# A change to a kernel

A Trainium2 kernel in raw Bass. Each change is traced through the code before it is run; then its result is given, and at the end why.

## The inputs

From the reference program:

~~~python
D_MODEL = 2048
BATCH = 1
SEQ = 256
DEPTH = 1
CHUNK = 64
PLE_DIM = 256
ATT_HEAD_DIM = 64
ATT_HEADS = D_MODEL // ATT_HEAD_DIM
ATT_KV_HEADS = ATT_HEADS // 8
WINDOW = 128
WIN_CHUNKS = WINDOW // CHUNK
ROPE_THETA = 10000.0
ATT_WIDTH = ATT_HEADS * ATT_HEAD_DIM
ATT_KV_WIDTH = ATT_KV_HEADS * ATT_HEAD_DIM
DN_KEY_DIM = 128
DN_VAL_DIM = 128
DN_HEADS = D_MODEL // DN_VAL_DIM
DN_QK_WIDTH = DN_HEADS * DN_KEY_DIM
DN_V_WIDTH = DN_HEADS * DN_VAL_DIM
DN_CONV_CH = 2 * DN_QK_WIDTH + DN_V_WIDTH
CONV_WIDTH = 4
D_FF = ((8 * D_MODEL + 3 * 256 - 1) // (3 * 256)) * 256
IN_SPLITS = (ATT_WIDTH, ATT_KV_WIDTH, ATT_KV_WIDTH, DN_QK_WIDTH, DN_QK_WIDTH, DN_V_WIDTH,
             DN_V_WIDTH, DN_HEADS, DN_HEADS, D_MODEL, D_MODEL)
IN_IS_VALUE = (False, False, True, False, False, True, False, False, False, False, False)
IN_WIDTH = sum(IN_SPLITS)
LN_EPS = 1e-5
RMS_EPS = 1e-6
L2_EPS = 1e-6
DEEPNORM_ALPHA = (2.0 * DEPTH) ** 0.25
~~~

The reference program's inputs, by name, type and shape:

~~~text
x: float32 [1, 256, 2048]
p: float32 [1, 1, 256, 256]
w_in: float32 [1, 2048, 14880]
b_in: float32 [1, 14880]
att_sinks: float32 [1, 32]
dn_conv_w: float32 [1, 4, 6144]
dn_a_log: float32 [1, 16]
dn_dt_bias: float32 [1, 16]
dn_norm_g: float32 [1, 128]
w_br_att: float32 [1, 2048, 2048]
w_br_dn: float32 [1, 2048, 2048]
w_out: float32 [1, 2048, 2048]
ln_mix_g: float32 [1, 2048]
ln_mix_b: float32 [1, 2048]
w_ffn_gate: float32 [1, 2048, 5632]
w_ffn_up: float32 [1, 2048, 5632]
w_ffn_down: float32 [1, 5632, 2048]
w_ple_gate: float32 [1, 2048, 2048]
b_ple_gate: float32 [1, 2048]
w_ple_proj: float32 [1, 256, 2048]
ln_ffn_g: float32 [1, 2048]
ln_ffn_b: float32 [1, 2048]
~~~

## The kernel

This version passes the check below. Parts that the changes do not touch are left out, as marked.

~~~python
from contextlib import ExitStack
import numpy as np
import concourse.bass as bass
from concourse import mybir
F32 = mybir.dt.float32
F32R = mybir.dt.float32r
ALU = mybir.AluOpType
ACT = mybir.ActivationFunctionType
AX = mybir.AxisListType
ds = bass.ds
P = 128
T = 256
TT = T // P
D = 2048
KT = D // P
CH = 64
NCH = T // CH
HEADS = 16
PAIRS = HEADS // 2
ATT_HEADS, HD, KV = 32, 64, 4
# ... lines 21 to 30 left out
AQ, AK, AV = 0, 2048, 2304
DQ, DK, DV, DZ = 2560, 4608, 6656, 8704
DB, GA, GB = 10752, 10784, 12832
# ... lines 34 to 45 left out
LEAD = 6
LEVELS = (1, 2, 4, 8, 16, 32)
C_IDENT, C_CUM, C_CAUSAL, C_ONES = 0, 128, 256, 384
C_NEGM = 512
C_NEGMT = C_NEGM + 128 * len(LEVELS)
C_COS = C_NEGMT + 128 * len(LEVELS)
C_SIN = C_COS + TT * 32
C_PREV = C_SIN + TT * 32
C_KEEP = C_PREV + PAIRS
C_SAME, C_SEL0, C_SEL1 = C_KEEP, C_KEEP + 128, C_KEEP + 256
# ... lines 56 to 64 stand in the diff
    return ONCE_OF[name][1] if name in ONCE_OF else v
SERIES = {"tanh": (0, 4), "a_level": (1, 5), "inverse": (0, 5), "inverse_t": (0, 6),
          "y_prod": (1, 5), "y_out": (1, 5), "x_prod": (1, 4), "xt_prod": (1, 5), "v_prod": (0, 4), "v_out": (0, 4),
          "o_prod": (0, 4), "rhs": (1, 3), "state": (0, 3), "ks_prod": (1, 3)}
def nth(name, n, p):
    first, count = SERIES[name]
    return count * p + n - first + 1
def constants():
# ... lines 73 to 76 left out
    c[:, C_IDENT:C_IDENT + P] = i == j
    c[:, C_CUM:C_CUM + P] = same & (i <= j)
    c[:, C_CAUSAL:C_CAUSAL + P] = np.where(same & (j <= i), 0.0, BIG)
# ... lines 80 to 95 left out
class Pos:
    def __init__(self, q, per=0, i=0):
        self.q, self.dyn = q, per * i
    def val(self, n, k=1):
        return (self.q + n) * k + self.dyn * k
    def slot(self, n):
        return (self.q + n) % RING
    def raw(self, n):
        u = (self.q + n) // 4
        return u % RAW, 16 * (u // RAW + 1) + self.dyn
def build(nc, A, out):
    ctx = ExitStack()
    with ctx:
        at = [nc.sbuf_base + (-nc.sbuf_base) % 32]
        def place(name, shape, dtype=F32, where=None):
            size = 4
            for n in shape[1:]:
                size *= n
            size += -size % 32
            top = at if where is None else where
            if size >= 1024:
                top[0] += -top[0] % 512
            off = top[0]
            top[0] += size
            assert off + size <= nc.sbuf_usable_end, (name, off, size)
            return nc.alloc_sbuf_tensor_at(name, shape, dtype, offset=off)
# ... lines 122 to 126 left out
        xh = place("xh", [P, KT, T], F32R)
        xl = place("xl", [P, KT, T], F32R)
# ... lines 129 to 131 left out
        qb_at = at[0]
        qbuf = place("qbuf", [P, PAIRS, 512])
# ... lines 134 to 136 left out
        cst = place("cst", [P, C_KEEP])
        bcol = place("bcol", [P, 97])
        cw = place("cw", [P, 4, 48])
        graw = place("graw", [P, TT, HEADS])
        gcol = place("gcol", [P, TT, HEADS])
        beta = place("beta", [P, TT, HEADS])
        bhalf = place("bhalf", [P, TT, HEADS])
        nbeg = place("nbeg", [P, TT, HEADS])
# ... lines 145 to 152 left out
        vall = place("vall", [P, PAIRS, 2, HD])
# ... lines 154 to 171 left out
        QK = place("QK", [P, 4, P])
        QKT = place("QKT", [P, 4, P])
        bv = place("bv", [P, 4, P])
        kd = place("kd", [P, 4, P])
        S = place("S", [P, 2, P])
# ... lines 177 to 179 left out
        pTE = place("pTE", [P, 512], where=o)
        pTO = place("pTO", [P, 512], where=o)
# ... lines 182 to 186 left out
        vS = place("vS", [P, 2, HD])
        sm = place("sm", [P, 8, 8])
        o = [odn_at]
        xrow = place("xrow", [P, TT, D], where=o)
        o = [ws_at]
        rowsA = place("rowsA", [P, 3, P], where=o)
        biasq = place("biasq", [P, 2560], where=o)
        krow = place("krow", [P, TT, 512], where=o)
# ... lines 195 to 208 stand in the diff
        gt = place("gt", [P, 2, 2, T], where=o)
        yt = place("yt", [P, 2, 2, T], where=o)
        o = [qb_at]
        merged = place("merged", [P, KT, T], where=o)
        o = [qb_at]
        res = place("res", [P, TT, D], where=o)
        hid_at = o[0]
        hh = place("hh", [P, FT, T], F32R, where=o)
        hl = place("hl", [P, FT, T], F32R, where=o)
        ff = place("ff", [P, 2, 2, T], where=o)
        o = [ws_at]
        lng = place("lng", [P, D], where=o)
        lnb = place("lnb", [P, D], where=o)
        pb = place("pb", [P, D], where=o)
        pg = place("pg", [P, 2, TT, 512], where=o)
        lns = place("lns", [P, TT, 32], where=o)
# ... lines 225 to 227 left out
        dense = ctx.enter_context(nc.psum_tensor("dense", [P, 4, 512], F32))
        C = ctx.enter_context(nc.psum_tensor("chain", [P, 4, 512], F32))
        sems = {}
        def sem(name):
            name = ONCE_OF[name][0] if name in ONCE_OF else name
            if name not in sems:
                sems[name] = ctx.enter_context(nc.semaphore(name))
            return sems[name]
# ... lines 236 to 250 left out
        def att_cols(b):
            return qbuf[:, 2 * (b // 2):2 * (b // 2) + 2, :].rearrange("p t (u c) -> p u t c", u=4)[
                :, 2 * (b % 2):2 * (b % 2) + 2]
        lnst_of = {1: lns, 2: lnst}
        w_in = A["w_in"][0]
# ... lines 256 to 258 left out
        @block.sync
        def _(sp):
            def load(pos, u, src, shape=(8, 256)):
                n = 4 * u
                slot, val = pos.raw(n)
                if (pos.q + n) // 4 >= RAW:
                    sp.wait_ge(sem("lo_ready"), pos.val(n - 4 * RAW + 4))
                dst = raw[:, slot, :shape[0] * shape[1]].rearrange("p (k n) -> p k n", k=shape[0])
# ... lines 267 to 277 stand in the diff
                        load(Pos(16 + 16 * e, 32, m), j,
                             rows_unit(w_in, 4 * j, ds(1024 * m + 512 * e, 512)), (4, 512))
            sp.wait_ge(sem("rows_out"), 1)
            v4 = vall[:].rearrange("p (g t) n d -> p g t n d", g=KV)
            kr = krow[:, :, 256:512].rearrange("p t (g d) -> p t g d", g=KV)
            sp.dma_start(v4[0:64, :, 1, 0, :], kr[64:128, 0, :, :]).then_inc(sem("v_moved"), 16)
            sp.dma_start(v4[64:128, :, 0, 0, :], kr[0:64, 0, :, :]).then_inc(sem("v_moved"), 16)
            sp.dma_start(v4[64:128, :, 1, 0, :], kr[0:64, 1, :, :]).then_inc(sem("v_moved"), 16)
            with sp.Fori(0, PAIRS) as i:
                for s, off in enumerate((DQ, DK, DV, DZ)):
                    for h in range(2):
                        load(Pos(4 * U_LOOP, 32, i), 2 * s + h, unit_cols(w_in, h, ds(off + 256 * i, 256)))
            for off, w, base in ((GA, A["w_br_att"][0], U_YA), (GB, A["w_br_dn"][0], U_YD)):
                with sp.Fori(0, 8) as j:
                    for h in range(2):
                        load(Pos(4 * base, 16, j), h, unit_cols(w_in, h, ds(32 * (8 * j + off // 32), 256)))
# ... lines 294 to 307 left out
            with sp.Fori(0, FF // 256) as f:
                for g, w in enumerate((A["w_ffn_gate"][0], A["w_ffn_up"][0])):
                    for h in range(2):
                        load(Pos(4 * U_FFN, 16, f), 2 * g + h, unit_cols(w, h, ds(256 * f, 256)))
            for c in range(4):
                for j in range(FT // 4):
                    load(Pos(4 * U_DOWN), (FT // 4) * c + j,
                         rows_unit(A["w_ffn_down"][0], 4 * j, slice(512 * c, 512 * c + 512)), (4, 512))
            for n in range(2 * TT):
                t, c = n // 2, slice(1024 * (n % 2), 1024 * (n % 2) + 1024)
                sp.wait_ge(sem("out_rows"), n + 1)
                sp.dma_start(out[0][t * P:(t + 1) * P, c], res[:, t, c]).then_inc(sem("stored"), 16)
            sp.wait_ge(sem("stored"), 16 * 2 * TT)
        @block.gpsimd
        def _(pool):
            pool.memset(kTall[:].rearrange("p (g t) n -> p g t n", t=TT)[:, :, 0, 0:64], 0.0).then_inc(sem("k_zero"), 1)
# ... lines 324 to 331 stand in the diff
            pool.dma_start(rowsA[0:64, 0, :], rows(b_in[DQ:DB])).then_inc(sem("rows_in"), 16)
            pool.dma_start(rowsA[64:96, 0, :], rows(b_in[GA:GB + D])).then_inc(sem("rows_in"), 16)
            pool.dma_start(rowsA[96:97, 0, :], A["dn_norm_g"][0:1]).then_inc(sem("rows_in"), 16)
            taps = A["dn_conv_w"][0].rearrange("j (t p) -> (j t) p", p=P)
            pool.dma_start(rowsA[:, 1, :], taps[0:128]).then_inc(sem("rows_in"), 16)
            pool.dma_start(rowsA[0:64, 2, :], taps[128:192]).then_inc(sem("rows_in"), 16)
            pool.dma_start(cst2[:], A["consts"][:, C_KEEP:C_END]).then_inc(sem("cst2_in"), 16)
            pool.dma_start(prow[:], A["p"][0, 0].rearrange("(t p) n -> p t n", p=P)).then_inc(sem("p_in"), 16)
            pool.dma_start(sinkraw[:], A["att_sinks"][0].partition_broadcast(P)).then_inc(sem("sink_in"), 16)
            with pool.Fori(0, PAIRS) as p:
# ... lines 342 to 347 left out
            pool.dma_start(res[:], A["x"][0].rearrange("(t p) n -> p t n", p=P)).then_inc(sem("res_in"), 16)
            pool.dma_start(lng[:], A["ln_mix_g"][0].partition_broadcast(P)).then_inc(sem("ln1_in"), 16)
            pool.dma_start(lnb[:], A["ln_mix_b"][0].partition_broadcast(P)).then_inc(sem("ln1_in"), 16)
            pool.dma_start(pb[:], A["b_ple_gate"][0].partition_broadcast(P)).then_inc(sem("pb_in"), 16)
            pool.wait_ge(sem("quarter_done"), 4 * U_DOWN)
            pool.dma_start(lng2[:], A["ln_ffn_g"][0].partition_broadcast(P)).then_inc(sem("ln2_in"), 16)
            pool.dma_start(lnb2[:], A["ln_ffn_b"][0].partition_broadcast(P)).then_inc(sem("ln2_in"), 16)
        @block.tensor
        def _(pe):
            def cols_quarter(pos, n, j, bank, mh, ml):
                pe.wait_ge(sem("lo_ready"), pos.val(n + 1))
                s = pos.slot(n)
                for kk in range(2):
                    k = 2 * j + kk
                    for f in range(2):
                        wh = hi[:, s, kk * 256 + f * P:kk * 256 + f * P + P]
                        wl = lo[:, s, kk * 256 + f * P:kk * 256 + f * P + P]
                        o = dense[:, bank + f, 0:T]
                        pe.matmul(o, wh, mh[:, k, :], start=(k == 0), stop=False)
                        pe.matmul(o, wh, ml[:, k, :], start=False, stop=False)
                        mm = pe.matmul(o, wl, mh[:, k, :], start=False, stop=(k == KT - 1))
                mm.then_inc(sem("quarter_done"), 1)
            def rows_quarter(pos, n, k, nk, bank, sh, sl):
                pe.wait_ge(sem("lo_ready"), pos.val(n + 1))
                s = pos.slot(n)
                for t in range(TT):
                    o = dense[:, bank + t, :]
                    ah, al = sh[:, k, t * P:t * P + P], sl[:, k, t * P:t * P + P]
                    pe.matmul(o, ah, hi[:, s, :], start=(k == 0), stop=False)
# ... lines 377 to 387 stand in the diff
                    for t in range(TT):
# ... lines 389 to 404 stand in the diff
            pe.transpose(C[:, 2, 0:64], rowsA[0:64, 2, :], cst[0:64, C_IDENT:C_IDENT + 64])
            pe.wait_ge(sem("p_in"), 16)
            for k in range(2):
# ... lines 408 to 418 stand in the diff
                pe.matmul(C[:, 0, 32 + 16 * t:48 + 16 * t], cst2[:, 0:P], r, start=True, stop=True)
                for b in range(2):
                    c = 2 * t + b
# ... lines 422 to 434 stand in the diff
                    tr = pe.transpose(C[:, 1 + g // 2, (2 * (g % 2) + t) * P:(2 * (g % 2) + t) * P + P],
                                      krot[:, t, g].rearrange("p a d -> p (a d)"), ident)
            tr.then_inc(sem("k_cols"), 1)
            def blk(m, x):
                return m[:, x, :]
            def norms(p):
                pe.wait_ge(sem("sqk"), p + 1)
                pe.matmul(C[:, 0, :], ones, flat(kh[:]), start=True, stop=True).then_inc(sem("ss_k"), 1)
# ... lines 443 to 446 left out
            def v_to_rows(p):
                pe.wait_ge(sem("silv"), p + 1)
                for h in range(2):
                    for t in range(TT):
                        tr = pe.transpose(C[:, 3, (2 * h + t) * P:(2 * h + t) * P + P], cv[:, h, t * P:t * P + P], ident)
                tr.then_inc(sem("v_rows"), 1)
            def kk_qk(p):
                pe.wait_ge(sem("khat"), p + 1)
                for x in range(4):
                    c = slice((x % 2) * P, (x % 2) * P + P)
                    mm = pe.matmul(C[:, 0, x * P:x * P + P], kh[:, x // 2, c], kh[:, x // 2, c], start=True, stop=True)
                mm.then_inc(sem("KK"), 1)
                pe.wait_ge(sem("qhat"), p + 1)
                for x in range(4):
                    c = slice((x % 2) * P, (x % 2) * P + P)
                    mm = pe.matmul(C[:, 1, x * P:x * P + P], qh[:, x // 2, c], kh[:, x // 2, c], start=True, stop=True)
                mm.then_inc(sem("QKp"), 1)
            def k_to_rows(p):
                pe.wait_ge(sem("bv"), p + 1)
                for h in range(2):
                    for t in range(TT):
                        tr = pe.transpose(C[:, 3, (2 * h + t) * P:(2 * h + t) * P + P], kh[:, h, t * P:t * P + P], ident)
                tr.then_inc(sem("k_rows"), 1)
            def turn_masks(p):
                pe.wait_ge(sem("A"), p + 1)
                for x in range(4):
                    tr = pe.transpose(C[:, 0, x * P:x * P + P], Am[:, x, :], ident)
                tr.then_inc(sem("A_t"), 1)
                pe.wait_ge(sem("QKm"), p + 1)
                for x in range(4):
                    tr = pe.transpose(C[:, 1, x * P:x * P + P], QK[:, x, :], ident)
                tr.then_inc(sem("QK_t"), 1)
            def inv_y(p, n):
                pe.wait_ge(sem("a_level"), nth("a_level", n, p))
                pe.wait_ge(sem("inverse"), nth("inverse", n - 1, p))
                for x in range(4):
                    mm = pe.matmul(C[:, 2, x * P:x * P + P], (tmp, tmu)[n % 2][:, x, :], Tm[:, x, :], start=True, stop=True)
                mm.then_inc(sem("y_prod"), 1)
            def inv_x(p, n):
                pe.wait_ge(sem("y_out"), nth("y_out", n, p))
                pe.wait_ge(sem("inverse_t"), nth("inverse_t", n - 1, p))
                if n < 5:
                    for x in range(4):
                        mm = pe.matmul(C[:, 0, x * P:x * P + P], Um[:, x, :], Ym[:, x, :], start=True, stop=True)
                    mm.then_inc(sem("x_prod"), 1)
                for x in range(4):
                    mm = pe.matmul(C[:, 1, x * P:x * P + P], Ym[:, x, :], Um[:, x, :], start=True, stop=True)
                mm.then_inc(sem("xt_prod"), 1)
            def scan_ks(p, c):
                b, R = c % 2, slice(CH * (c % 2), CH * (c % 2) + CH)
                pe.wait_ge(sem("state"), nth("state", c - 1, p))
                for h in range(2):
                    mm = pe.matmul(C[R, 1, h * P:h * P + P], kh[:, h, CH * c:CH * c + CH], S[:, h, :], start=True, stop=True)
                mm.then_inc(sem("ks_prod"), 1)
            def scan_v(p, c):
                R = slice(CH * (c % 2), CH * (c % 2) + CH)
# ... lines 503 to 506 left out
                for h in range(2):
                    x = 2 * h + c // 2
                    mm = pe.matmul(C[R, 2, h * P:h * P + P], Um[:, x, CH * (c % 2):CH * (c % 2) + CH],
                                   bv[:, x, :] if c == 0 else rr[:, h, :], start=True, stop=True)
                mm.then_inc(sem("v_prod"), 1)
            def scan_o(p, c, att):
# ... lines 513 to 518 left out
                for h in range(2):
# ... lines 520 to 523 left out
                    mm = pe.matmul(o, vn[R, h, :], QKT[R, x, CH * b:CH * b + CH], start=(c == 0), stop=True)
                if c < 3:
                    for h in range(2):
                        x = 2 * h + c // 2
                        mm = pe.matmul(C[:, 0, h * P:h * P + P], kd[R, x, :], vn[R, h, :], start=True, stop=True)
# ... lines 529 to 532 left out
            def att_q(i, chain):
# ... lines 534 to 536 left out
                for u in range(4):
                    tr = pe.transpose(C[:, 3, u * P:u * P + P], qr[:].rearrange("p h d -> p (h d)")[:, u * P:u * P + P], ident)
                tr.then_inc(sem("q_cols"), 1)
            def att_scores(i, n, b):
# ... lines 541 to 546 left out
                R = slice(64 * b, 64 * b + 64)
                for j in range(2):
                    r = 2 * b + j
                    mm = pe.matmul(C[:, 3, r * P:r * P + P], qT[R, n, 2 * j:2 * j + 2, :].rearrange("p a c -> p (a c)"),
                                   kS[R, CH * n:CH * n + P], start=True, stop=True)
                mm.then_inc(sem(f"sc{n}{b}"), 1)
            def att_turn(i, n):
# ... lines 554 to 557 left out
                for r in range(4):
                    tr = pe.transpose(C[:, 3, r * P:r * P + P], m[:, r, :], ident)
                tr.then_inc(sem(f"pt{n}"), 1)
            def att_pv(i):
                pe.wait_ge(sem("pTO"), i + 1)
                for n in range(2):
                    m = pTE if n == 0 else pTO
                    for b in range(2):
                        mm = pe.matmul(C[64 * b:64 * b + 64, 3, n * T:n * T + T], vS[:, n, :], m[:, b * T:b * T + T],
# ... lines 567 to 657 left out
            def p_product(pos):
                for n in range(4):
                    pe.wait_ge(sem("lo_ready"), pos.val(n + 1))
                    s = pos.slot(n)
                    for t in range(TT):
# ... lines 663 to 666 left out
                        mm = pe.matmul(o, a, lo[:, s, :], start=False, stop=(n >= 2))
                    mm.then_inc(sem("quarter_done"), 1)
            p_product(Pos(4 * U_PLE))
            for b in range(8):
# ... lines 671 to 674 left out
                for k in range(2):
                    for t in range(TT):
                        tr = pe.transpose(dense[:, b % 4, (2 * k + t) * P:(2 * k + t) * P + P],
# ... lines 678 to 698 left out
            for c in range(4):
# ... lines 700 to 705 left out
                for k in range(FT):
                    if c == 0:
                        pe.wait_ge(sem("hid_lo"), k // 2 + 1)
                    rows_quarter(Pos(4 * U_DOWN), FT * c + k, k, FT, 2 * ((c + 1) % 2), hh, hl)
        @block.scalar
        def _(act):
            def split(pos, n):
                slot, val = pos.raw(n)
                if (pos.q + n) % 4 == 0:
                    act.wait_ge(sem(f"raw_in{slot}"), val)
                if pos.q + n >= RING:
                    act.wait_ge(sem("quarter_done"), pos.val(n - RING + 1))
# ... lines 718 to 748 stand in the diff
            act.activation(dall[:].rearrange("p c h -> p (c h)"), C[:, 0, 64:128], ACT.Exp).then_inc(sem("dall"), 1)
            act.wait_ge(sem("k_cols"), due("k_cols"))
            act.wait_ge(sem("k_zero"), 1)
            for g in range(KV):
                c0 = (g % 2) * T
                act.activation(kTall[:, 2 * g, 64:192], C[:, 1 + g // 2, c0:c0 + 128],
                               ACT.Copy).then_inc(sem("kT_out"), 1)
                act.activation(kTall[:, 2 * g + 1, :], C[:, 1 + g // 2, c0 + 64:c0 + 256],
                               ACT.Copy).then_inc(sem("kT_out"), 1)
            def pad_in(i, s):
                for f in range(2):
                    if f == 0:
                        act.wait_ge(sem("quarter_done"), 4 * U_LOOP + 8 * (s + 1) + 32 * i)
# ... lines 762 to 765 left out
                        else:
                            act.wait_ge(sem("pad_zero"), due("pad_zero"))
# ... lines 768 to 782 left out
            def chain_k(k, p):
                if k == 0:
                    act.wait_ge(sem("quarter_done"), 4 * U_LOOP + 32 + 32 * p)
# ... lines 786 to 815 left out
                elif k in (15, 18, 21, 24):
                    c = (k - 15) // 3
                    R = slice(CH * (c % 2), CH * (c % 2) + CH)
# ... lines 819 to 821 left out
                    if c == 3:
                        act.wait_ge(sem("o_prod"), nth("o_prod", 3, p))
                        act.activation(flat(tmp[:]), C[:, 3, :], ACT.Square,
                                       scale=float(P) ** -0.5).then_inc(sem("sqo"), 1)
# ... lines 826 to 904 left out
                        act.wait_ge(sem("quarter_done"), pos.val(8 - LEAD))
# ... lines 906 to 919 left out
            act.wait_ge(sem("quarter_done"), 4 * U_YD)
# ... lines 921 to 927 left out
            act.wait_ge(sem("quarter_done"), 4 * U_OUT)
            for b in range(8):
                act.activation(flat(xh[:, 2 * b:2 * b + 2, :]), flat(merged[:, 2 * b:2 * b + 2, :]), ACT.Copy,
                               scale=0.5).then_inc(sem("m_hi"), 1)
# ... lines 932 to 943 left out
            for n in range(72):
                split(Pos(4 * U_PLE + LEAD), n)
                if n in (20, 36, 52, 71):
                    g = (20, 36, 52, 71).index(n)
                    act.wait_ge(sem("pgate"), g + 1)
                    act.activation(flat(pg[:, g % 2]), flat(pg[:, g % 2]), ACT.Tanh,
                                   scale=0.5).then_inc(sem("ptanh"), 1)
            def ffn_turn(f, n):
                pos = Pos(4 * U_FFN + LEAD, 16, f)
                for k in range(n):
                    split(pos, k)
                    if k == 7:
                        act.wait_ge(sem("quarter_done"), 4 * U_FFN + 8 + 16 * f)
# ... lines 957 to 959 left out
                    if k == 15:
                        act.wait_ge(sem("ff_prod"), f + 1)
                        act.activation(hh[:, ds(2 * f, 2), :], ff[:, 1], ACT.Copy).then_inc(sem("hid_hi"), 1)
# ... lines 963 to 966 left out
            for n in range(4 * FT - LEAD):
                split(Pos(4 * U_DOWN + LEAD), n)
# ... lines 969 to 971 left out
        def _(dve):
            def split(pos, n):
                slot = pos.raw(n)[0]
                dve.wait_ge(sem("hi_ready"), pos.val(n + 1))
                off = ((pos.q + n) % 4) * 512
                dve.tensor_tensor(lo[:, pos.slot(n), :], raw[:, slot, off:off + 512],
                                  hi[:, pos.slot(n), :].bitcast(F32), ALU.subtract).then_inc(sem("lo_ready"), 1)
            steps = {}
            def own(kind):
                steps[kind] = steps.get(kind, 0) + 1
# ... lines 982 to 1003 stand in the diff
                              ALU.mult).then_inc(sem("taps_in"), 1)
            dve.wait_ge(sem("p_hi"), due("p_hi"))
            dve.scalar_tensor_tensor(flat(pl[:]), C[:, 3, :], 0.5, flat(ph[:]).bitcast(F32), ALU.mult,
                                     ALU.subtract).then_inc(sem("p_lo"), 1)
            dve.tensor_scalar(ghalf[:], bcol[:, 96:97], 0.5, None, ALU.mult)
            dve.tensor_scalar(hbias[:], bcol[:, 64:96], 0.5, None, ALU.mult).then_inc(sem("halves"), 1)
            dve.wait_ge(sem("sink_in"), 16)
            for a in range(2):
                R = slice(64 * a, 64 * a + 64)
                for b in range(2):
                    src = sinkraw[R, :].rearrange("p (g j r) -> p g j r", g=KV, j=2)[:, :, :, 2 * a + b]
# ... lines 1015 to 1017 left out
            last.then_inc(sem("sinks_in"), 1)
            def gates_part(j):
                e, z, z2, acc = st[:, 4], st[:, 6], st[:, 7], st[:, 8]
                if j == 4:
                    dve.wait_ge(sem("eneg"), due("eneg"))
                    dve.tensor_scalar(st[:, 9], st[:, 1], 1.0, None, ALU.add).then_inc(sem(own("setup")), 1)
                    dve.wait_ge(sem("setup"), steps["setup"])
                    dve.reciprocal(beta[:], st[:, 9]).then_inc(sem(own("setup")), 1)
                    dve.wait_ge(sem("setup"), steps["setup"])
                    dve.tensor_scalar(bhalf[:], beta[:], 0.5, None, ALU.mult).then_inc(sem(own("setup")), 1)
                elif j == 5:
                    dve.wait_ge(sem("eabs"), due("eabs"))
                    dve.tensor_scalar(st[:, 9], e, 2.0, None, ALU.add).then_inc(sem(own("setup")), 1)
                    dve.wait_ge(sem("setup"), steps["setup"])
                    dve.reciprocal(st[:, 10], st[:, 9]).then_inc(sem(own("setup")), 1)
                    dve.wait_ge(sem("setup"), steps["setup"])
                    dve.tensor_tensor(z, e, st[:, 10], ALU.mult).then_inc(sem(own("setup")), 1)
                    dve.wait_ge(sem("setup"), steps["setup"])
                    dve.tensor_tensor(z2, z, z, ALU.mult).then_inc(sem(own("setup")), 1)
                    dve.wait_ge(sem("setup"), steps["setup"])
                    dve.tensor_scalar(acc, z2, 2.0 / 19, None, ALU.mult).then_inc(sem(own("setup")), 1)
                elif 6 <= j <= 13:
                    dve.wait_ge(sem("setup"), steps["setup"])
                    dve.scalar_tensor_tensor(acc, acc, 2.0 / (2 * (14 - j) + 1), z2, ALU.add,
                                             ALU.mult).then_inc(sem(own("setup")), 1)
                elif j == 14:
                    dve.wait_ge(sem("setup"), steps["setup"])
                    dve.scalar_tensor_tensor(acc, acc, 2.0, z, ALU.add, ALU.mult).then_inc(sem(own("setup")), 1)
                    dve.wait_ge(sem("setup"), steps["setup"])
                    dve.scalar_tensor_tensor(acc, st[:, 2], 0.0, acc, ALU.max, ALU.add).then_inc(sem(own("setup")), 1)
                    dve.wait_ge(sem("setup"), steps["setup"])
# ... lines 1049 to 1094 stand in the diff
            dve.memset(rr[:], 0.0)
            dve.memset(pad[:, :, 0:3], 0.0).then_inc(sem("pad_zero"), 1)
            dve.scalar_tensor_tensor(nbeg[:], st[:, 5], -1.0, beta[:], ALU.mult, ALU.mult).then_inc(sem("nbeg"), 1)
            def conv(i, k):
                n = k - 9
                if not 0 <= n < 24:
                    return
                s, j, f = n // 8, n % 8 // 2, n % 2
# ... lines 1103 to 1105 left out
                tap = cw[:, j, ds(16 * s + f + 2 * i, 1)]
                src = pad[:, f, j:j + T]
# ... lines 1108 to 1112 left out
                else:
                    dve.scalar_tensor_tensor(dst, src, tap, dst, ALU.mult, ALU.add).then_inc(sem(name), 1)
# ... lines 1115 to 1124 left out
            def chain_k(k, p):
# ... lines 1126 to 1156 left out
                    a.then_inc(sem("A"), 1)
# ... lines 1158 to 1160 left out
                    dve.wait_ge(sem("A"), p + 1)
# ... lines 1162 to 1178 left out
                elif k in (17, 20, 23):
                    c = (k - 14) // 3
                    R = slice(CH * (c % 2), CH * (c % 2) + CH)
# ... lines 1182 to 1204 left out
            def att_k(k, i):
                if k == 3:
# ... lines 1207 to 1209 left out
                    ts = flat(sO[:]).rearrange("p (h c) -> p h c", c=32)
                    cos = cst[:, ds(C_COS + 32 * t, 32)].unsqueeze(1).to_broadcast([P, 16, 32])
                    sin = cst[:, ds(C_SIN + 32 * t, 32)].unsqueeze(1).to_broadcast([P, 16, 32])
# ... lines 1213 to 1216 left out
                    ts = ts.rearrange("p (h a) c -> p h a c", a=2)
# ... lines 1218 to 1286 left out
                dve.wait_ge(sem("quarter_done"), 4 * U_YA + 16 + 16 * j)
# ... lines 1288 to 1300 left out
                dve.wait_ge(sem("quarter_done"), 4 * U_YD + 16 + 16 * j)
# ... lines 1302 to 1328 left out
            for c in range(4):
                for k in range(16):
                    split(Pos(4 * U_OUT + LEAD), 16 * c + k)
                dve.wait_ge(sem("quarter_done"), 4 * U_OUT + 16 * (c + 1))
                if c == 0:
                    dve.wait_ge(sem("res_in"), 16)
                b0 = 2 * ((c + 1) % 2)
# ... lines 1336 to 1353 left out
            def ple_gate(g):
                dve.wait_ge(sem("quarter_done"), 4 * U_PLE + GATE_AT[g] + 16)
                b0 = 2 * ((g + 1) % 2)
# ... lines 1357 to 1361 left out
                dve.wait_ge(sem("quarter_done"), 4 * U_PLE + P_AT[g // 2] + 4)
# ... lines 1363 to 1380 left out
                dve.wait_ge(sem("quarter_done"), 4 * U_FFN + 16 + 16 * f)
# ... lines 1382 to 1390 left out
            for c in range(4):
# ... lines 1392 to 1394 left out
                dve.wait_ge(sem("quarter_done"), 4 * U_DOWN + FT * (c + 1))
                b0 = 2 * ((c + 1) % 2)
# ... lines 1397 to 1411 left out
def kernel(**inputs):
# ... lines 1413 to 1417 left out
    A = {key[3:-5]: nc.dram_tensor(key, a.shape, mybir.dt.from_np(a.dtype), kind="ExternalInput").ap()
# ... lines 1419 to 1423 left out
~~~

## The check

Each version is built for the chip and then run in the instruction-level simulator with its race detector on. The run must end, and the outputs must be finite and agree with the reference within bounds. A version can fail by a data race, a semaphore race, a deadlock, NaN or inf, wrong values, a read of memory that it has not written, or a refusal by the build. The simulator fills memory that was never written with NaN and refuses most reads of bytes that still belong to an earlier tile.

## Change 1, to the kernel above

~~~diff
--- before.py
+++ after.py
@@ -56,9 +56,9 @@
 C_END = C_KEEP + 384
 ONCE = {
     "scalar_setup": ("wdb_hi", "ealog", "bcol", "p_hi", "eneg", "yabs", "eabs", "eg", "kdecs", "dall"),
-    "vector_setup": ("wdb_lo", "dbda_rows", "dt_sum", "taps_in", "p_lo", "halves", "sinks_in", "graw",
-                     "gcol_in", "gsums_out", "k_rot", "pad_zero", "nbeg"),
-    "tensor_setup": ("dbda", "set_cols", "gsums", "k_cols"),
+    "vector_setup": ("wdb_lo", "k_rot", "dbda_cols", "taps_in", "p_lo", "halves", "sinks_in", "dbda_rows", "dt_sum",
+                     "graw", "gcol_in", "gsums_out", "pad_zero", "nbeg"),
+    "tensor_setup": ("set_cols", "dbda", "dbda_t", "gsums", "k_cols"),
 }
 ONCE_OF = {name: (kind, n + 1) for kind, names in ONCE.items() for n, name in enumerate(names)}
 def due(name, v=1):
@@ -195,14 +195,17 @@
         krot = place("krot", [P, TT, KV, 2, HD], where=o)
         krt = place("krt", [P, TT, 16, 32], where=o)
         st = place("st", [P, 16, TT, HEADS], where=o)
-        wdb = place("wdb", [P, KT, 32], where=o)
-        wdbh = place("wdbh", [P, KT, 32], F32R, where=o)
-        wdbl = place("wdbl", [P, KT, 32], F32R, where=o)
+        wdb = place("wdb", [P, KT, P], where=o)
         cst2 = place("cst2", [P, C_END - C_KEEP], where=o)
         gbias = place("gbias", [P, 64], where=o)
         sinkraw = place("sinkraw", [P, ATT_HEADS], where=o)
         prow = place("prow", [P, TT, PLE], where=o)
         dbda = place("dbda", [P, TT, 32], where=o)
+        dbT = place("dbT", [P, T], where=o)
+        dbcol = place("dbcol", [P, 1], where=o)
+        o = [qb_at]
+        wdbh = place("wdbh", [P, KT, P], F32R, where=o)
+        wdbl = place("wdbl", [P, KT, P], F32R, where=o)
         o = [ws_at]
         bh = place("bh", [P, KT, T], F32R, where=o)
         bl = place("bl", [P, KT, T], F32R, where=o)
@@ -267,11 +270,12 @@
                 sp.dma_start(dst, src).then_inc(sem(f"raw_in{slot}"), 16)
             def rows_unit(w, k0, col):
                 return w[P * k0:P * k0 + 512, col].rearrange("(k p) n -> p k n", p=P)
-            sp.dma_start(cst[:], A["consts"][:, 0:C_KEEP]).then_inc(sem("cst_in"), 16)
+            sp.dma_start(cst[:, 0:P], A["consts"][:, 0:P]).then_inc(sem("ident_in"), 16)
             for t in range(TT):
                 sp.dma_start(xrow[:, t, :], A["x"][0][t * P:(t + 1) * P]).then_inc(sem(f"x_in{t}"), 16)
             for j in range(4):
                 load(Pos(0), j, rows_unit(w_in, 4 * j, slice(AK, AK + 512)), (4, 512))
+            sp.dma_start(cst[:, P:C_KEEP], A["consts"][:, P:C_KEEP]).then_inc(sem("cst_in"), 16)
             with sp.Fori(0, 2) as m:
                 for e in range(2):
                     for j in range(4):
@@ -324,8 +328,10 @@
             pool.memset(vall[:].rearrange("p (g t) n d -> p g t n d", t=TT)[0:64, :, 0, 0, :], 0.0).then_inc(sem("v_zero"), 1)
             b_in = A["b_in"][0]
             rows = lambda v: v.rearrange("(r p) -> r p", p=P)
-            pool.dma_start(wdb[:], w_in[:, DB:DB + 32].rearrange("(k p) n -> p k n", p=P)).then_inc(sem("wdb_in"), 16)
-            pool.dma_start(gbias[:, 0:32], b_in[DB:DB + 32].partition_broadcast(P)).then_inc(sem("g_in"), 16)
+            pool.wait_ge(sem("x_in0"), 16)
+            pool.wait_ge(sem("x_in1"), 16)
+            pool.dma_start(wdb[:], w_in[:, DB:DB + P].rearrange("(k p) n -> p k n", p=P)).then_inc(sem("wdb_in"), 16)
+            pool.dma_start(dbcol[0:32, :], b_in[DB:DB + 32].rearrange("(p n) -> p n", n=1)).then_inc(sem("g_in"), 16)
             pool.dma_start(gbias[:, 32:48], A["dn_a_log"][0].partition_broadcast(P)).then_inc(sem("g_in"), 16)
             pool.dma_start(gbias[:, 48:64], A["dn_dt_bias"][0].partition_broadcast(P)).then_inc(sem("g_in"), 16)
             pool.dma_start(biasq[:], b_in[0:2560].partition_broadcast(P)).then_inc(sem("bq_in"), 16)
@@ -377,11 +383,7 @@
                     pe.matmul(o, al, hi[:, s, :], start=False, stop=False)
                     mm = pe.matmul(o, ah, lo[:, s, :], start=False, stop=(k == nk - 1))
                 mm.then_inc(sem("quarter_done"), 1)
-            pe.wait_ge(sem("cst_in"), 16)
-            for b in range(8):
-                if b == 0:
-                    for t in range(TT):
-                        pe.wait_ge(sem(f"x_in{t}"), 16)
+            def x_to_cols(b):
                 if b >= 4:
                     pe.wait_ge(sem("x_lo"), b - 3)
                 for k in range(2):
@@ -389,16 +391,17 @@
                         tr = pe.transpose(C[:, b % 4, (2 * k + t) * P:(2 * k + t) * P + P],
                                           xrow[:, t, (2 * b + k) * P:(2 * b + k) * P + P], ident)
                 tr.then_inc(sem("x_cols"), 1)
-            pe.wait_ge(sem("wdb_lo"), due("wdb_lo"))
-            pe.wait_ge(sem("x_lo"), 8)
+            pe.wait_ge(sem("ident_in"), 16)
             for t in range(TT):
-                for k in range(KT):
-                    o = C[:, 0, 32 * t:32 * t + 32]
-                    ah, al = xh[:, k, t * P:t * P + P], xl[:, k, t * P:t * P + P]
-                    pe.matmul(o, ah, wdbh[:, k, :], start=(k == 0), stop=False)
-                    pe.matmul(o, al, wdbh[:, k, :], start=False, stop=False)
-                    mm = pe.matmul(o, ah, wdbl[:, k, :], start=False, stop=(k == KT - 1))
-            mm.then_inc(sem("dbda"), 1)
+                pe.wait_ge(sem(f"x_in{t}"), 16)
+            for b in range(4):
+                x_to_cols(b)
+            for j in range(16):
+                if j % 2 == 0:
+                    pe.wait_ge(sem("x_lo"), j // 2 + 1)
+                rows_quarter(Pos(0), j, j, 16, 0, xh, xl)
+                if j % 2 == 1 and j < 8:
+                    x_to_cols(4 + j // 2)
             pe.wait_ge(sem("rows_in"), 80)
             pe.transpose(C[:, 1, 0:97], rowsA[0:97, 0, :], cst[0:97, C_IDENT:C_IDENT + 97])
             pe.transpose(C[:, 1, 128:256], rowsA[:, 1, :], ident)
@@ -408,11 +411,30 @@
                 for t in range(TT):
                     tr = pe.transpose(C[:, 3, (2 * k + t) * P:(2 * k + t) * P + P], prow[:, t, k * P:k * P + P], ident)
             tr.then_inc(sem("set_cols"), 1)
-            for j in range(16):
-                rows_quarter(Pos(0), j, j, 16, 0, xh, xl)
+            pe.wait_ge(sem("wdb_lo"), due("wdb_lo"))
+            for k in range(KT):
+                o = C[:, 0, 0:T]
+                pe.matmul(o, wdbh[:, k, :], xh[:, k, :], start=(k == 0), stop=False)
+                pe.matmul(o, wdbh[:, k, :], xl[:, k, :], start=False, stop=False)
+                mm = pe.matmul(o, wdbl[:, k, :], xh[:, k, :], start=False, stop=(k == KT - 1))
+            mm.then_inc(sem("dbda"), 1)
+            def q_rows(m, e):
+                if e == 1:
+                    pe.wait_ge(sem("rows_out"), 2 * m + 1)
+                elif m == 1:
+                    pe.wait_ge(sem("rows_out"), 2)
+                for j in range(16):
+                    rows_quarter(Pos(16 + 16 * e + 32 * m), j, j, 16, 2 * ((1 + e) % 2), xh, xl)
+                    if m == 0 and e == 0 and j == 1:
+                        pe.wait_ge(sem("dbda_cols"), due("dbda_cols"))
+                        for t in range(TT):
+                            tr = pe.transpose(C[:, 0, T + 32 * t:T + 32 * t + 32], dbT[0:32, t * P:t * P + P],
+                                              cst[0:32, C_IDENT:C_IDENT + 32])
+                        tr.then_inc(sem("dbda_t"), 1)
+            q_rows(0, 0)
             pe.wait_ge(sem("graw"), due("graw"))
+            pe.wait_ge(sem("cst_in"), 16)
             pe.wait_ge(sem("cst2_in"), 16)
-            pe.wait_ge(sem("p_lo"), due("p_lo"))
             for t in range(TT):
                 r = graw[:, t, :]
                 pe.matmul(C[:, 0, 16 * t:16 * t + 16], cst[:, C_CUM:C_CUM + P], r, start=True, stop=True)
@@ -422,13 +444,11 @@
                     mm = pe.matmul(C[:, 0, 64 + 16 * c:80 + 16 * c], cst2[:, P + P * b:2 * P + P * b], r,
                                    start=True, stop=True)
             mm.then_inc(sem("gsums"), 1)
-            with pe.Fori(0, 2) as m:
-                for e in range(2):
-                    if e == 1:
-                        pe.wait_ge(sem("rows_out"), 2 * m + 1)
-                    for j in range(16):
-                        rows_quarter(Pos(16 + 16 * e, 32, m), j, j, 16, 2 * ((1 + e) % 2), xh, xl)
-                pe.wait_ge(sem("rows_out"), 2 * m + 2)
+            q_rows(0, 1)
+            q_rows(1, 0)
+            q_rows(1, 1)
+            pe.wait_ge(sem("rows_out"), 4)
+            pe.wait_ge(sem("p_lo"), due("p_lo"))
             pe.wait_ge(sem("k_rot"), due("k_rot"))
             for g in range(KV):
                 for t in range(TT):
@@ -718,31 +738,32 @@
                 off = ((pos.q + n) % 4) * 512
                 act.activation(hi[:, pos.slot(n), :], raw[:, slot, off:off + 512],
                                ACT.Copy).then_inc(sem("hi_ready"), 1)
-            act.wait_ge(sem("wdb_in"), 16)
-            act.activation(wdbh[:], wdb[:], ACT.Copy).then_inc(sem("wdb_hi"), 1)
             for b in range(8):
                 act.wait_ge(sem("x_cols"), b + 1)
                 act.activation(flat(xh[:, 2 * b:2 * b + 2, :]), C[:, b % 4, :], ACT.Copy).then_inc(sem("x_hi"), 1)
-            for n in range(LEAD):
-                split(Pos(0), n)
+                if b < LEAD:
+                    split(Pos(0), b)
+            for j in range(16):
+                split(Pos(LEAD), j)
+                if j == 5:
+                    act.wait_ge(sem("wdb_in"), 16)
+                    act.activation(wdbh[:], wdb[:], ACT.Copy).then_inc(sem("wdb_hi"), 1)
             act.wait_ge(sem("g_in"), 48)
             act.activation(st[:, 0, 0, :], gbias[:, 32:48], ACT.Exp).then_inc(sem("ealog"), 1)
             act.wait_ge(sem("set_cols"), due("set_cols"))
             act.activation(bcol[:], C[:, 1, 0:97], ACT.Copy).then_inc(sem("bcol"), 1)
             act.activation(flat(ph[:]), C[:, 3, :], ACT.Copy, scale=0.5).then_inc(sem("p_hi"), 1)
-            for j in range(16):
-                split(Pos(LEAD), j)
-                if j == 3:
-                    act.wait_ge(sem("dbda_rows"), due("dbda_rows"))
-                    act.activation(st[:, 1], dbda[:, :, 0:16], ACT.Exp, scale=-1.0).then_inc(sem("eneg"), 1)
-                    act.wait_ge(sem("dt_sum"), due("dt_sum"))
-                    act.activation(st[:, 3], st[:, 2], ACT.Abs).then_inc(sem("yabs"), 1)
-                    act.wait_ge(sem("yabs"), due("yabs"))
-                    act.activation(st[:, 4], st[:, 3], ACT.Exp, scale=-1.0).then_inc(sem("eabs"), 1)
-            with act.Fori(0, 2) as m:
+            for m in range(2):
                 for e in range(2):
                     for j in range(16):
-                        split(Pos(16 + 16 * e + LEAD, 32, m), j)
+                        split(Pos(16 + 16 * e + 32 * m + LEAD), j)
+                        if m == 0 and e == 0 and j == 3:
+                            act.wait_ge(sem("dbda_rows"), due("dbda_rows"))
+                            act.activation(st[:, 1], dbda[:, :, 0:16], ACT.Exp, scale=-1.0).then_inc(sem("eneg"), 1)
+                            act.wait_ge(sem("dt_sum"), due("dt_sum"))
+                            act.activation(st[:, 3], st[:, 2], ACT.Abs).then_inc(sem("yabs"), 1)
+                            act.wait_ge(sem("yabs"), due("yabs"))
+                            act.activation(st[:, 4], st[:, 3], ACT.Exp, scale=-1.0).then_inc(sem("eabs"), 1)
             act.wait_ge(sem("gsums_out"), due("gsums_out"))
             act.activation(st[:, 5], gcol[:], ACT.Exp).then_inc(sem("eg"), 1)
             act.activation(kdecs[:], st[:, 6], ACT.Exp).then_inc(sem("kdecs"), 1)
@@ -982,22 +1003,44 @@
                 return kind
             for k, v in enumerate((4 * L2_EPS, P * 4 * L2_EPS, RMS_EPS, LN_EPS)):
                 dve.memset(epsc[:, k:k + 1], v)
-            dve.wait_ge(sem("wdb_hi"), due("wdb_hi"))
-            dve.tensor_tensor(wdbl[:], wdb[:], wdbh[:].bitcast(F32), ALU.subtract).then_inc(sem("wdb_lo"), 1)
             for b in range(8):
                 dve.wait_ge(sem("x_hi"), b + 1)
                 dve.tensor_tensor(flat(xl[:, 2 * b:2 * b + 2, :]), C[:, b % 4, :],
                                   flat(xh[:, 2 * b:2 * b + 2, :]).bitcast(F32), ALU.subtract).then_inc(sem("x_lo"), 1)
-            for n in range(LEAD):
-                split(Pos(0), n)
+                if b < LEAD:
+                    split(Pos(0), b)
+            for j in range(16):
+                split(Pos(LEAD), j)
+                if j == 5:
+                    dve.wait_ge(sem("wdb_hi"), due("wdb_hi"))
+                    dve.tensor_tensor(wdbl[:], wdb[:], wdbh[:].bitcast(F32), ALU.subtract).then_inc(sem("wdb_lo"), 1)
+            dve.wait_ge(sem("quarter_done"), 16)
+            dve.wait_ge(sem("bq_in"), 16)
+            dve.scalar_tensor_tensor(krow[:], dense[:, 0:2, :], 1.0,
+                                     biasq[:, AK:AK + 512].unsqueeze(1).to_broadcast([P, TT, 512]), ALU.mult,
+                                     ALU.add).then_inc(sem("rows_out"), 1)
+            dve.wait_ge(sem("rows_out"), 1)
+            dve.wait_ge(sem("v_zero"), 1)
+            dve.wait_ge(sem("cst_in"), 16)
+            for t in range(TT):
+                q = krow[:, t, 0:256].rearrange("p (h c) -> p h c", c=32)
+                cos = cst[:, C_COS + 32 * t:C_COS + 32 * t + 32].unsqueeze(1).to_broadcast([P, 2 * KV, 32])
+                sin = cst[:, C_SIN + 32 * t:C_SIN + 32 * t + 32].unsqueeze(1).to_broadcast([P, 2 * KV, 32])
+                dve.tensor_tensor(krt[:, t, 0:8], q, cos, ALU.mult).then_inc(sem(own("setup")), 1)
+                dve.tensor_tensor(krt[:, t, 8:16], q, sin, ALU.mult).then_inc(sem(own("setup")), 1)
+                dve.wait_ge(sem("setup"), steps["setup"])
+                tc = krt[:, t, 0:8].rearrange("p (h a) c -> p h a c", a=2)
+                ts = krt[:, t, 8:16].rearrange("p (h a) c -> p h a c", a=2)
+                for d in range(2):
+                    dve.tensor_tensor(krot[:, t, :, d, 0:32], tc[:, :, 0], ts[:, :, 1], ALU.subtract)
+                    dve.tensor_tensor(krot[:, t, :, d, 32:64], tc[:, :, 1], ts[:, :, 0], ALU.add)
+            dve.tensor_scalar(vall[:, :, 1, :].rearrange("p (g t) d -> p t g d", t=TT),
+                              krow[:, :, 256:512].rearrange("p t (g d) -> p t g d", g=KV), 1.0, None,
+                              ALU.mult).then_inc(sem("k_rot"), 1)
             dve.wait_ge(sem("dbda"), due("dbda"))
             dve.wait_ge(sem("g_in"), 48)
-            dve.tensor_tensor(dbda[:], C[:, 0, 0:64].rearrange("p (t n) -> p t n", t=TT),
-                              gbias[:, 0:32].unsqueeze(1).to_broadcast([P, TT, 32]),
-                              ALU.add).then_inc(sem("dbda_rows"), 1)
-            dve.wait_ge(sem("dbda_rows"), due("dbda_rows"))
-            dve.tensor_tensor(st[:, 2], dbda[:, :, 16:32], gbias[:, 48:64].unsqueeze(1).to_broadcast([P, TT, 16]),
-                              ALU.add).then_inc(sem("dt_sum"), 1)
+            dve.tensor_scalar(dbT[0:32, :], C[0:32, 0, 0:T], dbcol[0:32, 0:1], None,
+                              ALU.add).then_inc(sem("dbda_cols"), 1)
             dve.wait_ge(sem("bcol"), due("bcol"))
             dve.tensor_scalar(cw[:].rearrange("p j t -> p (j t)")[:, 0:128], C[:, 1, 128:256], 1.0, None, ALU.mult)
             dve.tensor_scalar(cw[:].rearrange("p j t -> p (j t)")[:, 128:192], C[:, 2, 0:64], 1.0, None,
@@ -1049,46 +1092,35 @@
                     dve.wait_ge(sem("ealog"), due("ealog"))
                     dve.scalar_tensor_tensor(graw[:], acc, -1.0, st[:, 0, 0:1, :].to_broadcast([P, TT, HEADS]),
                                              ALU.mult, ALU.mult).then_inc(sem("graw"), 1)
-            for j in range(16):
-                split(Pos(LEAD), j)
-                gates_part(j)
-            dve.wait_ge(sem("quarter_done"), 16)
-            dve.wait_ge(sem("bq_in"), 16)
-            dve.scalar_tensor_tensor(krow[:], dense[:, 0:2, :], 1.0,
-                                     biasq[:, AK:AK + 512].unsqueeze(1).to_broadcast([P, TT, 512]), ALU.mult,
-                                     ALU.add).then_inc(sem("rows_out"), 1)
-            dve.wait_ge(sem("gsums"), due("gsums"))
-            dve.tensor_scalar(gcol[:].rearrange("p t h -> p (t h)"), C[:, 0, 0:32], 1.0, None,
-                              ALU.mult).then_inc(sem("gcol_in"), 1)
-            dve.wait_ge(sem("gcol_in"), due("gcol_in"))
-            dve.tensor_tensor(st[:, 6].rearrange("p t h -> p (t h)"), C[:, 0, 32:64],
-                              gcol[:].rearrange("p t h -> p (t h)"), ALU.subtract).then_inc(sem("gsums_out"), 1)
-            dve.wait_ge(sem("rows_out"), 1)
-            dve.wait_ge(sem("v_zero"), 1)
-            for t in range(TT):
-                q = krow[:, t, 0:256].rearrange("p (h c) -> p h c", c=32)
-                cos = cst[:, C_COS + 32 * t:C_COS + 32 * t + 32].unsqueeze(1).to_broadcast([P, 2 * KV, 32])
-                sin = cst[:, C_SIN + 32 * t:C_SIN + 32 * t + 32].unsqueeze(1).to_broadcast([P, 2 * KV, 32])
-                dve.tensor_tensor(krt[:, t, 0:8], q, cos, ALU.mult).then_inc(sem(own("setup")), 1)
-                dve.tensor_tensor(krt[:, t, 8:16], q, sin, ALU.mult).then_inc(sem(own("setup")), 1)
-                dve.wait_ge(sem("setup"), steps["setup"])
-                tc = krt[:, t, 0:8].rearrange("p (h a) c -> p h a c", a=2)
-                ts = krt[:, t, 8:16].rearrange("p (h a) c -> p h a c", a=2)
-                for d in range(2):
-                    dve.tensor_tensor(krot[:, t, :, d, 0:32], tc[:, :, 0], ts[:, :, 1], ALU.subtract)
-                    dve.tensor_tensor(krot[:, t, :, d, 32:64], tc[:, :, 1], ts[:, :, 0], ALU.add)
-            dve.tensor_scalar(vall[:, :, 1, :].rearrange("p (g t) d -> p t g d", t=TT),
-                              krow[:, :, 256:512].rearrange("p t (g d) -> p t g d", g=KV), 1.0, None,
-                              ALU.mult).then_inc(sem("k_rot"), 1)
-            with dve.Fori(0, 2) as m:
+            def gate_sums():
+                dve.wait_ge(sem("gsums"), due("gsums"))
+                dve.tensor_scalar(gcol[:].rearrange("p t h -> p (t h)"), C[:, 0, 0:32], 1.0, None,
+                                  ALU.mult).then_inc(sem("gcol_in"), 1)
+                dve.wait_ge(sem("gcol_in"), due("gcol_in"))
+                dve.tensor_tensor(st[:, 6].rearrange("p t h -> p (t h)"), C[:, 0, 32:64],
+                                  gcol[:].rearrange("p t h -> p (t h)"), ALU.subtract).then_inc(sem("gsums_out"), 1)
+            for m in range(2):
                 for e in range(2):
-                    pos = Pos(16 + 16 * e, 32, m)
+                    pos = Pos(16 + 16 * e + 32 * m)
                     for j in range(16):
-                        split(Pos(16 + 16 * e + LEAD, 32, m), j)
+                        split(Pos(16 + 16 * e + 32 * m + LEAD), j)
+                        if m == 0 and e == 0:
+                            if j == 2:
+                                dve.wait_ge(sem("dbda_t"), due("dbda_t"))
+                                dve.tensor_scalar(dbda[:], C[:, 0, T:T + 64].rearrange("p (t n) -> p t n", t=TT), 1.0,
+                                                  None, ALU.mult).then_inc(sem("dbda_rows"), 1)
+                                dve.wait_ge(sem("dbda_rows"), due("dbda_rows"))
+                                dve.tensor_tensor(st[:, 2], dbda[:, :, 16:32],
+                                                  gbias[:, 48:64].unsqueeze(1).to_broadcast([P, TT, 16]),
+                                                  ALU.add).then_inc(sem("dt_sum"), 1)
+                            gates_part(j)
+                        if m == 0 and e == 1 and j == 4:
+                            gate_sums()
                     dve.wait_ge(sem("quarter_done"), pos.val(16))
                     b0 = 2 * ((1 + e) % 2)
-                    dve.scalar_tensor_tensor(qbuf[:, ds(4 * m + 2 * e, 2), :], dense[:, b0:b0 + 2, :], 1.0,
-                                             biasq[:, ds(1024 * m + 512 * e, 512)].unsqueeze(1).to_broadcast([P, TT, 512]),
+                    dve.scalar_tensor_tensor(qbuf[:, 4 * m + 2 * e:4 * m + 2 * e + 2, :], dense[:, b0:b0 + 2, :], 1.0,
+                                             biasq[:, 1024 * m + 512 * e:1024 * m + 512 * e + 512].unsqueeze(
+                                                 1).to_broadcast([P, TT, 512]),
                                              ALU.mult, ALU.add).then_inc(sem("rows_out"), 1)
             dve.wait_ge(sem("eg"), due("eg"))
             dve.wait_ge(sem("rows_out"), 5)
~~~

### Trace

1. Hunks in order, without judgement.
 - ONCE: the vector series gains "dbda_cols" and moves "k_rot" to second place. The tensor series becomes set_cols, dbda, dbda_t, gsums, k_cols.
 - Placement: wdb grows to [P, KT, P]; dbT and dbcol are new; wdbh and wdbl move to qb_at, over qbuf.
 - SP: the constants load splits into "ident_in" (columns 0:128) and a later "cst_in".
 - Pool: waits on x_in0 and x_in1; wider wdb load; dbcol replaces gbias[:, 0:32].
 - PE: `x_to_cols(b)` becomes a function, with b 0..3 issued first and b 4..7 interleaved into the 16 k/v quarters. The dbda product is transposed and moved later. `q_rows` replaces the Fori loop, with dbda_t inside.
 - ACT: Pos(0) splits move into the b loop; the wdb copy moves to j == 5; the q loop is unrolled.
 - DVE: the same split moves; krow, rotation, dbT, gates and gate_sums are reordered.

2. Series order on DVE. The printed increments run wdb_lo, k_rot, dbda_cols, taps_in, p_lo, halves, sinks_in, dbda_rows, dt_sum, graw, gcol_in, gsums_out, pad_zero, nbeg. That is the list in ONCE. On PE they run set_cols, dbda, dbda_t, gsums, k_cols, also the list. On ACT: wdb_hi, ealog, bcol, p_hi, eneg, yabs, eabs, eg, kdecs (in order), dall. The counts agree with `due`.

3. Does wdbh/wdbl under qbuf lose data? Each is 16*128*4 = 8192 bytes, together 16384. qbuf is 8*512*4 = 16384, so the pair covers exactly qbuf. The first printed qbuf write follows `dve.wait_ge(sem("quarter_done"), pos.val(16))` with pos.q = 16, so value 32. Quarter 32 is issued by PE after the dbda matmuls. The Trainium skill states that matmuls start and complete in program order, so the last reader of wdbh is done by then.

4. Is every new operand written before use? `cst[:, 0:P]` is the identity, since C_IDENT = 0, and PE waits on ident_in before the first transpose. The cos and sin reads wait on cst_in 16. C_CUM is read after PE's own cst_in wait. dbcol rows 0:32 are covered by g_in 48, because three loads still increment g_in. dbT[0:32] is written before dbda_cols. Only rows 0:32 of C bank 0 are read from the widened product. The wdb columns are DB to DB+128 = 10880, inside the input width of at least 12832.

5. Now the opening on three engines, by hand, with LEAD = 6. PE issues x_to_cols(0..3), so x_cols reaches 4. In the j loop, even j waits `x_lo >= j // 2 + 1`; every j then waits `lo_ready >= pos.val(n + 1)`, which for Pos(0) is j + 1. After odd j below 8 comes x_to_cols(4 + j // 2): b = 4 after j = 1, b = 5 after j = 3, b = 6 after j = 5, b = 7 after j = 7.

6. ACT and DVE trips.
 - ACT trip b waits x_cols b + 1, writes xh, and then `if b < LEAD: split(Pos(0), b)`.
 - DVE trip b waits x_hi b + 1, writes xl, and splits n = b when b < 6.
 - Trips 0 to 3 give x_lo 4 and lo_ready 4.
 - PE j = 0 needs x_lo 1 and lo_ready 1: met. j = 1 needs lo_ready 2: met.
 - x_to_cols(4) waits x_lo 1 and writes bank 0; the DVE read of bank 0 for b = 0 is finished. x_cols is 5.
 - Trip 4 runs on ACT and DVE: lo_ready 5.
 - PE j = 2 and 3 need lo_ready 3 and 4: met. x_to_cols(5) makes x_cols 6. Trip 5 gives lo_ready 6 and x_lo 6.
 - PE j = 4 needs x_lo 3 and lo_ready 5, j = 5 needs lo_ready 6: met. x_to_cols(6) makes x_cols 7.
 - Trip 6: x_hi 7, x_lo 7, and no split, as 6 < 6 is false. lo_ready stays 6.

7. Question: who raises lo_ready to 7 for j = 6? PE at j = 6 needs x_lo 4 (met) and, inside rows_quarter, lo_ready 7. The seventh split is n = 6, that is `split(Pos(LEAD), 0)`, which stands on both ACT and DVE after the whole `for b in range(8)` loop. ACT is at b = 7, in `act.wait_ge(sem("x_cols"), b + 1)`, asking for 8. DVE at b = 7 asks for x_hi 8, which ACT raises only after that wait.

8. The eighth x_cols increment comes from x_to_cols(7), which PE issues after rows_quarter j = 7, so after j = 6. PE waits for lo_ready 7, DVE waits for x_hi 8, ACT waits for x_cols 8, and PE is the only source of that. The cycle closes.

9. Could something else break it? The printed lo_ready increment is in DVE's `split` only, and DVE's stream is in order, held at b = 7. The printed x_cols increment is in x_to_cols only. SP and Pool raise neither. The hunks for these three loops are contiguous, so no unseen line stands inside them. The block does not depend on DMA timing or on RING: with six splits made, quarter 6 cannot start on any schedule. The earlier arrangement made all eight x_cols before any quarter, so the cycle arrives with the interleave.

10. Is there an earlier fault? C banks in the first seven transposes: bank b % 4 is rewritten only after x_lo b - 3, and ACT reads a bank before DVE does, through x_hi. Dense banks 0 and 1 are touched by PE alone so far. No race shows there. The ws_at area grows by roughly 3 KiB net (wdb up 6 KiB, 4 KiB moved out, dbT 1 KiB); its end stands partly in left-out lines, so the total cannot be formed.

11. Weighing. The race questions over qbuf, C banks and constants close. The circular wait among PE at j = 6, ACT at b = 7 and DVE at b = 7 is certain on every schedule and is met early in the run. A refusal over space is the only fault that could precede it, and nothing printed points to one. The forecast is a deadlock: lo_ready should stop at 6 and x_cols at 7.

Verdict before the run: it deadlocks (chance of passing: 3 in 100).

### Result

The version deadlocked.

~~~text
DeadlockException: Deadlock detected!
simulate(): machine quiescent with 54 timeline(s) still parked — deadlock:
  core 0 I-10650: parked on SemWait { wait: SyncWait { sync_type: semaphore, id: 108, ant_name: Some("lo_ready"), wait_mode: sem_ge_reg, wait_value: None, wait_reg: Some("SP_tmp_166") }, receive_overhead_ns: 0 }
  core 0 I-627: parked on SemWait { wait: SyncWait { sync_type: semaphore, id: 122, ant_name: Some("ATc"), wait_mode: sem_ge_reg, wait_value: None, wait_reg: Some("Pool_tmp_624") }, receive_overhead_ns: 35 }
  core 0 I-6412: parked on SemWait { wait: SyncWait { sync_type: semaphore, id: 131, ant_name: Some("x_cols"), wait_mode: sem_ge_imm, wait_value: Some(8), wait_reg: None }, receive_overhead_ns: 8 }
  core 0 I-736: parked on SemWait { wait: SyncWait { sync_type: semaphore, id: 108, ant_name: Some("lo_ready"), wait_mode: sem_ge_imm, wait_value: Some(7), wait_reg: None }, receive_overhead_ns: 29 }
[cut]
~~~

## Trying a fix

Step 8 found this cycle: "x_cols" 8 is ACT's wait at b = 7, and the immediate "lo_ready" 7 fits PE's at j = 6. The list is cut. All eight x_cols must precede quarter 6; issuing x_to_cols(4..7) after quarters 0..3 keeps the interleave.

~~~diff
--- before.py
+++ after.py
@@ -401,6 +401,6 @@
                     pe.wait_ge(sem("x_lo"), j // 2 + 1)
                 rows_quarter(Pos(0), j, j, 16, 0, xh, xl)
-                if j % 2 == 1 and j < 8:
-                    x_to_cols(4 + j // 2)
+                if j < 4:
+                    x_to_cols(4 + j)
             pe.wait_ge(sem("rows_in"), 80)
             pe.transpose(C[:, 1, 0:97], rowsA[0:97, 0, :], cst[0:97, C_IDENT:C_IDENT + 97])
~~~

Quarters 0 to 3 need at most lo_ready 4 and x_lo 2, and x_to_cols(7) needs x_lo 4; trips 0 to 3 supply all of them. Then x_cols is 8 before quarter 4, both b loops end, and split 6 follows. Bank reuse keeps its x_lo waits. The later waits on dbda_cols, dbda_t, graw and gsums trace through without a cycle. The remaining risk is a fault hidden behind the deadlock, such as an overlap in left-out placements. Chance of passing: 84 in 100.

The patched version passed the check.

The run confirms that the cycle is gone and that none it hid follows in the simulator; the patched version was not run on a chip. The patch cures the fault. The four late `x_to_cols` calls now follow quarters 0 to 3, not 1, 3, 5 and 7. "All eight x_cols must precede quarter 6" holds only while `if b < LEAD:` stays. The forecast's later waits lean on RING, in left-out lines.

## Why change 1 failed

The deciding rule comes from the code: each engine's stream stops at an unmet wait, so work that stands behind the wait cannot be what meets it. Before the change PE issued all eight groups of transposes ahead of its first quarter, so both b loops could end. A chip would hang too (not run); the Trainium skill's Debugging Trainium Hangs names unsatisfiable semaphore waits as a cause.

The trace in hindsight. The forecast was right, and by the true cause. Steps 7 and 8 decided it, and both hold. Step 10 left the space total open because lines were left out; the failing version built and ran, so no space refusal occurred. The trace's other checks, of qbuf, the C banks and the constants, fit the patched version's pass in this simulator. The trace named no second fault, and the run showed none.

To carry over. When a change interleaves producer steps into a consumer's loop, compare the consumer's first trip that needs work from after the other engines' loop with the trip that issues the last item those loops wait for: that item must be issued before the consumer waits for the later work.
